# The main-tile PEER query projections moved from fp32 matmuls to three-product float32r matmuls, with ScalarE and VectorE splitting each weight block into high and low parts

A Trainium2 kernel in raw Bass, reviewed for correctness before it was run.

## The reference

~~~python
import jax, jax.numpy as jnp
from jax import lax
import numpy as np
D_MODEL = 1024
BATCH = 1
SEQ = 512
DEPTH = 1
DEC_BATCH = 8
DEC_SEQ = 8
PAST_LEN = 1024
PAGE_SIZE = 128
MIX_DIM = D_MODEL
ATTN_DIM = MIX_DIM // 2
CONV_CH = MIX_DIM - ATTN_DIM
HEAD_DIM = 64
N_HEADS = ATTN_DIM // HEAD_DIM
N_KV_HEADS = 2
GQA_GROUP = N_HEADS // N_KV_HEADS
KV_DIM = N_KV_HEADS * HEAD_DIM
WINDOW = 128
ATTN_BLOCK = WINDOW
CONV_WIDTH = 31
IN_DIM = ATTN_DIM + 2 * KV_DIM + 2 * CONV_CH
SPLITS = [ATTN_DIM, ATTN_DIM + KV_DIM, ATTN_DIM + 2 * KV_DIM, ATTN_DIM + 2 * KV_DIM + CONV_CH]
PEER_HEADS = 8
N_KEYS = 128
N_EXPERTS = N_KEYS * N_KEYS
PEER_TOPK = 16
PEER_QDIM = 256
PEER_HALF = PEER_QDIM // 2
PEER_CHUNK = 128
EPS = 1e-6
NEG = -1e30
kernel_name = "hymba_swa_sink_conformer_peer_step"
def rms_norm(x, g):
    xf = x.astype(jnp.float32)
    y = xf * lax.rsqrt(jnp.mean(xf * xf, axis=-1, keepdims=True) + EPS)
    return (y * g.astype(jnp.float32)).astype(x.dtype)
def layer_norm(x, g, b):
    xf = x.astype(jnp.float32)
    mu = jnp.mean(xf, axis=-1, keepdims=True)
    var = jnp.mean(jnp.square(xf - mu), axis=-1, keepdims=True)
    y = (xf - mu) * lax.rsqrt(var + EPS)
    return (y * g.astype(jnp.float32) + b.astype(jnp.float32)).astype(x.dtype)
def _project(xn, w_in, q_g, k_g):
    lead = xn.shape[:-1]
    z = xn @ w_in
    q, k, v, val, gate = jnp.split(z, SPLITS, axis=-1)
    q = rms_norm(q.reshape(*lead, N_KV_HEADS, GQA_GROUP, HEAD_DIM), q_g)
    k = rms_norm(k.reshape(*lead, N_KV_HEADS, HEAD_DIM), k_g)
    v = v.reshape(*lead, N_KV_HEADS, HEAD_DIM)
    glu = val * jax.nn.sigmoid(gate)
    return q, k, v, glu
def _sink_attend(q, k, v, mask, sinks):
    s = jnp.einsum('...qkgd,...skd->...kgqs', q, k).astype(jnp.float32) * (HEAD_DIM ** -0.5)
    s = jnp.where(mask, s, NEG)
    sink = sinks.astype(jnp.float32).reshape(N_KV_HEADS, GQA_GROUP, 1, 1)
    m = jnp.maximum(jnp.max(s, axis=-1, keepdims=True), sink)
    p = jnp.exp(s - m)
    p = p / (jnp.sum(p, axis=-1, keepdims=True) + jnp.exp(sink - m))
    return jnp.einsum('...kgqs,...skd->...qkgd', p.astype(v.dtype), v)
def _attn_prompt(q, k, v, sinks):
    B, T = q.shape[0], q.shape[1]
    nb = T // ATTN_BLOCK
    qb = q.reshape(B, nb, ATTN_BLOCK, N_KV_HEADS, GQA_GROUP, HEAD_DIM)
    kb = k.reshape(B, nb, ATTN_BLOCK, N_KV_HEADS, HEAD_DIM)
    vb = v.reshape(B, nb, ATTN_BLOCK, N_KV_HEADS, HEAD_DIM)
    prev = lambda t: jnp.concatenate([jnp.zeros_like(t[:, :1]), t[:, :-1]], axis=1)
    kk = jnp.concatenate([prev(kb), kb], axis=2)
    vv = jnp.concatenate([prev(vb), vb], axis=2)
    start = jnp.arange(nb)[:, None, None] * ATTN_BLOCK
    qpos = start + jnp.arange(ATTN_BLOCK)[None, :, None]
    kpos = start + jnp.arange(2 * ATTN_BLOCK)[None, None, :] - ATTN_BLOCK
    mask = (kpos <= qpos) & (kpos > qpos - WINDOW) & (kpos >= 0)
    o = _sink_attend(qb, kk, vv, mask[:, None, None], sinks)
    return o.reshape(B, T, ATTN_DIM)
def _attn_sample(q, k, v, ck, cv, sinks):
    Bd, S = q.shape[0], q.shape[1]
    wb = ck.shape[1]
    kk = jnp.concatenate([ck, k], axis=1)
    vv = jnp.concatenate([cv, v], axis=1)
    qpos = PAST_LEN + jnp.arange(S)[:, None]
    kpos = PAST_LEN - wb + jnp.arange(wb + S)[None, :]
    mask = (kpos <= qpos) & (kpos > qpos - WINDOW)
    o = _sink_attend(q, kk, vv, mask, sinks)
    return o.reshape(Bd, S, ATTN_DIM), kk[:, -wb:], vv[:, -wb:]
def _conv_module(u_padded, w, b, ln_g, ln_b, pw):
    c = lax.conv_general_dilated(u_padded, w[:, None, :], window_strides=(1,), padding='VALID',
                                 dimension_numbers=('NWC', 'WIO', 'NWC'),
                                 feature_group_count=CONV_CH) + b
    return jax.nn.silu(layer_norm(c, ln_g, ln_b)) @ pw
def _merge(a, c, ga, gc, w_out):
    return jnp.concatenate([rms_norm(a, ga), rms_norm(c, gc)], axis=-1) @ w_out
def _peer(xn, wq, keys, u, v):
    lead = xn.shape[:-1]
    xt = xn.reshape(-1, D_MODEL)
    T = xt.shape[0]
    q = (xt @ wq).reshape(T, PEER_HEADS, 2, PEER_HALF).astype(jnp.float32)
    s = jnp.einsum('thpd,hpnd->thpn', q, keys.astype(jnp.float32))
    ts, ti = lax.top_k(s, PEER_TOPK)
    cand_s = (ts[:, :, 0, :, None] + ts[:, :, 1, None, :]).reshape(T, PEER_HEADS, PEER_TOPK * PEER_TOPK)
    cand_i = (ti[:, :, 0, :, None] * N_KEYS + ti[:, :, 1, None, :]).reshape(T, PEER_HEADS, PEER_TOPK * PEER_TOPK)
    best_s, pos = lax.top_k(cand_s, PEER_TOPK)
    idx = jnp.take_along_axis(cand_i, pos, axis=-1)
    gate = jax.nn.softmax(best_s, axis=-1).astype(xn.dtype)
    n_chunks = -(-T // PEER_CHUNK)
    pad = n_chunks * PEER_CHUNK - T
    xc = jnp.pad(xt, ((0, pad), (0, 0))).reshape(n_chunks, PEER_CHUNK, D_MODEL)
    ic = jnp.pad(idx, ((0, pad), (0, 0), (0, 0))).reshape(n_chunks, PEER_CHUNK, PEER_HEADS, PEER_TOPK)
    gc = jnp.pad(gate, ((0, pad), (0, 0), (0, 0))).reshape(n_chunks, PEER_CHUNK, PEER_HEADS, PEER_TOPK)
    def block(args):
        xb, ib, gb = args
        hu = jnp.einsum('chkd,cd->chk', jnp.take(u, ib, axis=0), xb)
        act = jax.nn.gelu(hu, approximate=False) * gb
        return jnp.einsum('chk,chkd->cd', act, jnp.take(v, ib, axis=0))
    out = lax.map(block, (xc, ic, gc)).reshape(-1, D_MODEL)[:T]
    return out.reshape(*lead, D_MODEL)
def setup_inputs(seed: int = 0) -> dict:
    key = jax.random.key(seed)
    ks = jax.random.split(key, 24)
    f32 = jnp.float32
    wbuf = min(WINDOW, PAST_LEN)
    nrm = lambda k, shape, scale: jax.random.normal(k, shape, f32) * scale
    gain = lambda k, shape: 1.0 + 0.02 * jax.random.normal(k, shape, f32)
    return {
        'x_prompt': nrm(ks[0], (BATCH, SEQ, D_MODEL), 1.0),
        'x_sample': nrm(ks[1], (DEC_BATCH, DEC_SEQ, D_MODEL), 1.0),
        'cache_k': nrm(ks[2], (DEPTH, DEC_BATCH, wbuf, N_KV_HEADS, HEAD_DIM), 1.0),
        'cache_v': nrm(ks[3], (DEPTH, DEC_BATCH, wbuf, N_KV_HEADS, HEAD_DIM), 1.0),
        'state_conv': nrm(ks[4], (DEPTH, DEC_BATCH, CONV_WIDTH - 1, CONV_CH), 0.5),
        'norm1_g': gain(ks[5], (DEPTH, D_MODEL)),
        'w_in': nrm(ks[6], (DEPTH, D_MODEL, IN_DIM), D_MODEL ** -0.5),
        'q_norm_g': gain(ks[7], (DEPTH, HEAD_DIM)),
        'k_norm_g': gain(ks[8], (DEPTH, HEAD_DIM)),
        'attn_sinks': nrm(ks[9], (DEPTH, N_HEADS), 0.5),
        'conv_w': nrm(ks[10], (DEPTH, CONV_WIDTH, CONV_CH), CONV_WIDTH ** -0.5),
        'conv_b': nrm(ks[11], (DEPTH, CONV_CH), 0.02),
        'conv_ln_g': gain(ks[12], (DEPTH, CONV_CH)),
        'conv_ln_b': nrm(ks[13], (DEPTH, CONV_CH), 0.02),
        'conv_pw_w': nrm(ks[14], (DEPTH, CONV_CH, CONV_CH), CONV_CH ** -0.5),
        'attn_out_g': gain(ks[15], (DEPTH, ATTN_DIM)),
        'conv_out_g': gain(ks[16], (DEPTH, CONV_CH)),
        'w_out': nrm(ks[17], (DEPTH, MIX_DIM, D_MODEL), MIX_DIM ** -0.5),
        'norm2_g': gain(ks[18], (DEPTH, D_MODEL)),
        'peer_wq': nrm(ks[19], (DEPTH, D_MODEL, PEER_HEADS * PEER_QDIM), D_MODEL ** -0.5),
        'peer_keys': nrm(ks[20], (DEPTH, PEER_HEADS, 2, N_KEYS, PEER_HALF), PEER_HALF ** -0.5),
        'peer_u': nrm(ks[21], (DEPTH, N_EXPERTS, D_MODEL), D_MODEL ** -0.5),
        'peer_v': nrm(ks[22], (DEPTH, N_EXPERTS, D_MODEL), 0.5),
    }
def reference(x_prompt, x_sample, cache_k, cache_v, state_conv, norm1_g, w_in, q_norm_g, k_norm_g,
              attn_sinks, conv_w, conv_b, conv_ln_g, conv_ln_b, conv_pw_w, attn_out_g, conv_out_g,
              w_out, norm2_g, peer_wq, peer_keys, peer_u, peer_v):
    xp, xs = x_prompt, x_sample
    pk, pv, pc, sk, sv, sc = [], [], [], [], [], []
    for l in range(DEPTH):
        xn = rms_norm(xp, norm1_g[l])
        q, k, v, glu = _project(xn, w_in[l], q_norm_g[l], k_norm_g[l])
        a = _attn_prompt(q, k, v, attn_sinks[l])
        zpad = jnp.zeros((xp.shape[0], CONV_WIDTH - 1, CONV_CH), glu.dtype)
        c = _conv_module(jnp.concatenate([zpad, glu], axis=1), conv_w[l], conv_b[l],
                         conv_ln_g[l], conv_ln_b[l], conv_pw_w[l])
        h = xp + _merge(a, c, attn_out_g[l], conv_out_g[l], w_out[l])
        xp = h + _peer(rms_norm(h, norm2_g[l]), peer_wq[l], peer_keys[l], peer_u[l], peer_v[l])
        pk.append(k[:, -WINDOW:])
        pv.append(v[:, -WINDOW:])
        pc.append(glu[:, -(CONV_WIDTH - 1):])
        xn = rms_norm(xs, norm1_g[l])
        q, k, v, glu = _project(xn, w_in[l], q_norm_g[l], k_norm_g[l])
        a, nk, nv = _attn_sample(q, k, v, cache_k[l], cache_v[l], attn_sinks[l])
        u_full = jnp.concatenate([state_conv[l], glu], axis=1)
        c = _conv_module(u_full, conv_w[l], conv_b[l], conv_ln_g[l], conv_ln_b[l], conv_pw_w[l])
        h = xs + _merge(a, c, attn_out_g[l], conv_out_g[l], w_out[l])
        xs = h + _peer(rms_norm(h, norm2_g[l]), peer_wq[l], peer_keys[l], peer_u[l], peer_v[l])
        sk.append(nk)
        sv.append(nv)
        sc.append(u_full[:, -(CONV_WIDTH - 1):])
    return (xp, xs, jnp.stack(pk), jnp.stack(pv), jnp.stack(pc), jnp.stack(sk), jnp.stack(sv), jnp.stack(sc))
_drawn_inputs = setup_inputs
def setup_inputs(seed=0):
    import zlib
    import numpy as np
    out = dict(_drawn_inputs(seed))
    spreads = {}
    factors = {'k_norm_g': 2.861, 'attn_sinks': 3.561, 'conv_ln_b': 2.704}
    for name, (base, spread) in spreads.items():
        noise = np.random.default_rng([zlib.crc32(name.encode()), seed]).standard_normal(out[name].shape)
        drawn = base * np.exp(spread * noise) if base else spread * noise
        out[name] = __import__('jax').numpy.asarray(drawn.astype(out[name].dtype))
    for name, factor in factors.items():
        out[name] = (out[name] * factor).astype(out[name].dtype)
    return out
~~~

## The kernel before

This version passed the check below.

Parts that the change does not touch are left out, as marked.

~~~python
import math
from contextlib import ExitStack
import concourse.bass as bass
from concourse import mybir
ALU = mybir.AluOpType
ACT = mybir.ActivationFunctionType
F32 = mybir.dt.float32
F32R = mybir.dt.float32r
I32 = mybir.dt.int32
U32 = mybir.dt.uint32
BF16 = mybir.dt.bfloat16
AX_X = mybir.AxisListType.X
P = 128
D = 1024
DC = D // P
SEQ = 512
NDB, DS = 8, 8
NS = NDB * DS
T = SEQ + NS
HD = 64
NKV, GQ = 2, 4
NH = NKV * GQ
CC = 4
TAPS = 31
PAD = TAPS - 1
WIN = 128
NEG = -1e30
LOW = -3e38
EPS = 1e-6
PH = 8
NM = 2 * PH
NKEY = 128
TOPK = 16
NPICK = PH * TOPK
NEXP = NKEY * NKEY
RING = 4
HALF = T // 2
DT = 384
GT = T - DT
DTI = DT // P
TA, TB = 3, 4
SLOTS = 7
RAWS = 3
TBLK = 24
NBLK = DT // TBLK
BATCH = 6
ABUF = 3
NBAT = DT // BATCH
JG = 16
NG = NKEY // JG
EP = 4
GL_TILES = (0, 1, 3, 4, 6, 7, 9, 10)
CUTS = ((0, 2, 16), (2, 4, 8), (4, 8, 4), (8, 16, 2))
NCAND = sum((b - a) * n for a, b, n in CUTS)
NROW = 3 * NPICK
UROW = NROW // 2
U_TOP = 17
U_PICK = 15
U_GATE = U_TOP + U_PICK * DTI
U_TAIL = NKEY - 5
def u_at(b):
    return U_GATE + b * (U_TAIL - U_GATE) // NBAT
ROWS_PICK = 21
B_ROW0 = ROWS_PICK * DTI
# ... lines 65 to 69 left out
RANKED = (TA, TB, 0, 1, 2)
ROWS_AFTER = {2: TA, 4: TB}
EXP_AFTER = {7: TA, 15: TB} | {U_TOP + U_PICK * _t + 9: _t for _t in range(DTI)}
KEYS_AFTER = {1: TA, 9: TB} | {U_TOP + U_PICK * _t: _t for _t in range(DTI)}
GELU_AFTER = {44: 0}
GELU_IN_V = {13: 1}
A_ORDER = [_m for _i in range(PH) for _m in (_i, _i + PH)]
# ... lines 77 to 79 left out
COLS = {}
# ... lines 81 to 85 left out
NCOL = _at
BLOCKS = ["K", "Q0", "Q1", "Q2", "Q3", "V"]
for _c in range(CC):
    BLOCKS += [f"val{_c}", f"gate{_c}"]
ROW_WO = len(BLOCKS) + 2
BLOCKS += ["pw0", "pw1"] + [f"woa{_m}" for _m in range(DC)] + [f"wob{_m}" for _m in range(DC)]
BLOCKS += [f"wqb{_m}" for _m in range(8)] + ["pwb0", "pwb1", "wqb8", "wqb9", "wo0", "wo1", "wo2", "wo3", "wqb10"]
BLOCKS += ["wo4", "wo5", "wo6", "wo7"] + [f"wqb{_m}" for _m in range(11, NM)] + [f"wqa{_m}" for _m in A_ORDER]
def block_row(n):
    name = BLOCKS[n]
    if name[:2] == "wo":
        return ROW_WO + int(name[-1])
# ... lines 98 to 100 left out
def block_use(n):
    name = BLOCKS[n]
    if name[:3] == "val":
        return f"glu{2 * int(name[3:])}"
# ... lines 105 to 107 left out
CONV_AT = [0, 1, 2, 3, 5, 6, 8]
TAPS_AT = [0, 4, 8, 12, 16, 20, 24, 28, TAPS]
TILES = [(0, 128), (128, 128), (256, 128), (384, 128), (512, 64)]
# ... lines 111 to 137 left out
def hymba_peer(nc, xT_d, wblk_d, cols_d, maskp_d, masks_d, ident_d, ckT_d, cv_d, state_d, keysT_d, u_d, v_d, uT_d,
# ... lines 139 to 151 left out
    with ExitStack() as ctx:
        def sb(name, shape, dt=F32):
            return ctx.enter_context(nc.sbuf_tensor(name, shape, dt))[:]
        def sem(name):
            return ctx.enter_context(nc.semaphore(name))
        ps = [ctx.enter_context(nc.psum_tensor(f"ps{i}", [P, 1024], F32)) for i in range(4)]
        hT = sb("hT", [P, DC, T])
        with ExitStack() as gemms:
            def eb(name, shape, dt=F32):
                return gemms.enter_context(nc.sbuf_tensor(name, shape, dt))[:]
# ... lines 162 to 165 left out
        with ExitStack() as gates:
            def gb(name, shape, dt=F32):
                return gates.enter_context(nc.sbuf_tensor(name, shape, dt))[:]
            kT3 = gb("kT3", [P, 3, DT])
            A = gb("gA", [P, ABUF, BATCH, NKEY])
            B = gb("gB", [P, ABUF, BATCH, NKEY])
# ... lines 172 to 178 left out
        with ExitStack() as mixer:
            def mb(name, shape, dt=F32):
                return mixer.enter_context(nc.sbuf_tensor(name, shape, dt))[:]
            mg = mb("mg", [P, DC, T])
            AT = mb("AT", [P, CC, DT])
# ... lines 184 to 197 left out
        with ExitStack() as last_loop:
            gel = last_loop.enter_context(nc.sbuf_tensor("gel", [P, EP, 2 * DT], F32))[:]
# ... lines 200 to 202 left out
        with ExitStack() as late:
            def lb(name, shape, dt=F32):
                return late.enter_context(nc.sbuf_tensor(name, shape, dt))[:]
# ... lines 206 to 226 left out
        with ExitStack() as ranking:
            keyx = ranking.enter_context(nc.sbuf_tensor("keyx", [P, 2 * PH * TOPK * TOPK], BF16))[:]
        acc = sb("acc", [P, 2, D])
        ring = sb("ring", [P, SLOTS, D])
        with ExitStack() as routing:
            def rb(name, shape, dt=F32):
                return routing.enter_context(nc.sbuf_tensor(name, shape, dt))[:]
            with ExitStack() as sums:
                cand = sums.enter_context(nc.sbuf_tensor("cand", [P, PH * NCAND], F32))[:]
# ... lines 236 to 247 left out
        ge_d = nc.dram_tensor("gelu_matrix", (NKEY // 2, P, 2 * DT), F32, kind="Internal").ap()
# ... lines 249 to 259 left out
        R = [sem(f"psum_ready{i}") for i in range(8)]
        F = [sem(f"psum_free{i}") for i in range(8)]
        w_in = [sem(f"w_landed{i}") for i in range(RING)]
        x_in = [sem(f"x_landed{c}") for c in range(DC)]
        s_ct = sem("consts_landed")
# ... lines 265 to 294 left out
        s_sqh = sem("sqh_ready")
        s_xn2 = sem("xn2_ready")
        s_top = sem("topk_ready")
        s_l1 = sem("keys_ranked")
        s_mv = sem("tileB_moved")
        s_up = sem("tileB_upper_ready")
        s_xh = sem("xh_ready")
        s_xl = sem("xl_ready")
        s_kf = sem("keys_as_floats")
        s_kx = sem("keys_expanded")
        s_kt3 = sem("picksT_ready")
        g_in = [sem(f"row_landed{i}") for i in range(SLOTS)]
        g_used = sem("row_used")
        s_hu2 = sem("hu_done")
        s_gel = sem("gelu_rows_ready")
        s_ab = sem("onehots_ready")
        s_ag = sem("gates_applied")
        s_gmm = sem("gate_batch_built")
        s_gev = sem("gate_batch_copied")
        s_gst = sem("gate_block_stored")
        r_in = [sem(f"raw_landed{i}") for i in range(RAWS)]
        s_hi = sem("hi_ready")
        s_lo = sem("lo_ready")
        s_hud = sem("hu_dense_ready")
        s_ge = sem("gelu_dense_ready")
        s_ges = [sem(f"gelu_stored{i}") for i in range(2)]
        e_in = [sem(f"gelu_landed{i}") for i in range(EP)]
        s_gl = [sem(f"gates_landed{i}") for i in range(2)]
        s_mu = sem("act_dense_ready")
        s_ah = sem("ah_ready")
        s_al = sem("al_ready")
        s_vd = sem("v_tile_used")
        s_yd = sem("y_dense_copied")
        s_ad = sem("act_chain")
        s_dd = sem("dve_chain")
        s_pd = sem("pool_chain")
        s_y = sem("acc_done")
        s_out = sem("y_stored")
        s_o2 = sem("small_outputs_stored")
        def mid(ap):
            return ap.rearrange("p (b s) -> p b s", b=NDB)
        block = ctx.enter_context(nc.Block())
        @block.sync
        def _(sp):
# ... lines 339 to 352 left out
            def load_block(n):
                if n >= RING:
                    pair, done = use[block_use(n - RING)]
                    sp.wait_ge(R[pair], done)
                if BLOCKS[n][:3] in ("woa", "wob"):
                    cut = (D // 2) * (BLOCKS[n][2] == "b")
                    sp.dma_start(wring[:, n % RING, 0:D // 2],
                                 wblk_d[block_row(n)][:, cut:cut + D // 2]).then_inc(w_in[n % RING], 16)
                else:
                    sp.dma_start(wring[:, n % RING, :], wblk_d[block_row(n)]).then_inc(w_in[n % RING], 16)
            def load_raw(s):
                src = uT_d[s] if s < NKEY else v_d[(s - NKEY) * P:(s - NKEY + 1) * P, :]
# ... lines 365 to 368 left out
            def after_u(n):
                sp.wait_ge(s_lo, n + 1)
                load_raw(n + RAWS)
                if n % 2 == 1 and n >= 3:
                    store_gelu((n - 3) // 2)
            def load_gelu(k):
# ... lines 375 to 441 left out
        def _(pe):
            nblk = [0]
            def take(name):
                for earlier in after[name]:
                    bank, n = use[earlier]
                    pe.wait_ge(F[bank], n)
                return region(name), R[use[name][0]]
            def gemm(name, rhs, kc=DC, cut=0, last=True, made=None, base=0):
                out, ready = take(name)
                n = nblk[0]
                if cut == 0:
                    pe.wait_ge(w_in[n % RING], 16 * (n // RING + 1))
                for k in range(kc):
                    if made is not None:
# ... lines 456 to 463 left out
            def group_gemm(name, src, kc, cut=0, last=True, made=None, base=0):
                out, ready = take(name)
                n = nblk[0]
                if cut == 0:
                    pe.wait_ge(w_in[n % RING], 16 * (n // RING + 1))
                for k in range(kc):
                    if made is not None:
# ... lines 471 to 505 left out
            n = nblk[0]
            pe.wait_ge(w_in[n % RING], 16 * (n // RING + 1))
            for t, (t0, w) in enumerate(TILES):
                for k in range(DC):
# ... lines 510 to 601 left out
            def square_mean(name, m, base, t0, w):
                if m == 0:
                    take(name)
                out, ready = region(name), R[use[name][0]]
                pe.wait_ge(s_sqh, base + m + 1)
                mm = nc.tensor.matmul(out[:, 0:w], on1024[:, :], xn[:, m, t0:t0 + w], start=(m == 0), stop=(m == DC - 1))
                if m == DC - 1:
                    mm.then_inc(ready, 1)
            for m in range(DC - 1):
                square_mean("ms2", m, 0, 0, DT)
                if m + 2 < DC:
                    group_gemm(f"wob{m + 2}", conv_a, CC)
            pe.wait_ge(s_cache, 48)
            pe.wait_ge(s_qk, 7)
            unit_scores(6)
            square_mean("ms2", DC - 1, 0, 0, DT)
            def queries(name, t0, w):
                out, ready = take(name)
                n = nblk[0]
                nblk[0] += 1
                pe.wait_ge(w_in[n % RING], 16 * (n // RING + 1))
                for k in range(DC):
                    if name in ("wqb0", "wqa0"):
                        pe.wait_ge(s_xn2, (t0 > 0) * DC + k + 1)
                    mm = nc.tensor.matmul(out[:, 0:w], wring[:, n % RING, k * P:(k + 1) * P], xn[:, k, t0:t0 + w],
                                          start=(k == 0), stop=(k == DC - 1))
                mm.then_inc(ready, 1)
            def scores(kind, m, tiles):
                pair, n = use[f"wq{kind}{m}"]
                pe.wait_ge(F[pair], n)
                out, ready = take(f"sc{kind}{m}")
                for i, t in enumerate(tiles):
                    t0, w = TILES[t]
                    mm = nc.tensor.matmul(out[0:w, i * P:(i + 1) * P], q2T[:, m % 2, t0:t0 + w], keysT[:, m, :],
                                          start=True, stop=True)
                mm.then_inc(ready, 1)
            def scores_a(k):
                m = A_ORDER[k]
                bank, n = use[f"wqa{m}"]
                pe.wait_ge(F[bank], n)
                out, ready = take(f"sca{m}")
                rows = slice(k % 2 * NS, (k % 2 + 1) * NS)
                nc.tensor.matmul(out[:, 0:P], q2T[:, k % 2, DT:SEQ], keysT[:, m, :], start=True, stop=True)
                nc.tensor.matmul(out[rows, P:2 * P], q2T[:, k % 2, SEQ:T], keysT[:, m, :], start=True,
                                 stop=True).then_inc(ready, 1)
            def token_rows(name, t, src, copies=1):
                t0, w = TILES[t]
                out, ready = take(name)
                for i in range(copies):
                    for c in range(DC):
                        part = out[i * w:(i + 1) * w, c * P:(c + 1) * P]
                        if i:
                            mm = nc.tensor.matmul(part, src[:, c, t0:t0 + w], ident[:, :], start=True, stop=True)
                        else:
                            mm = nc.tensor.transpose(part, src[:, c, t0:t0 + w], ident[:, :])
                mm.then_inc(ready, 1)
            def dense_u(n):
# ... lines 659 to 662 left out
                for c in range(DC):
                    w = slice(c * P, (c + 1) * P)
                    for k, (a, b) in enumerate(((hi, xh), (hi, xl), (lo, xh))):
                        mm = nc.tensor.matmul(out, a[:, n % 2, w], b[:, c, :], start=(c == 0 and k == 0),
                                              stop=(c == DC - 1 and k == 2))
                mm.then_inc(s_hud, 1)
            def sample_scores():
                out, ready = take("SS")
                for b in range(NDB):
                    for g in range(NKV):
                        grp, slot = b // 2, (b % 2) * 2 + g
                        rows = slice(g * HD, (g + 1) * HD)
                        o = out[slot * 32:slot * 32 + 32, (grp // 2) * 512 + (grp % 2) * 192:]
                        q = qS[rows, b * 32:(b + 1) * 32]
                        nc.tensor.matmul(o[:, 0:WIN], q, ckT[rows, b, :], start=True, stop=True)
                        mm = nc.tensor.matmul(o[:, WIN:WIN + NS], q, kT[rows, SEQ:T], start=True, stop=True)
                mm.then_inc(ready, 1)
            def sample_transposes():
                pe.wait_ge(s_p, 9)
                out, ready = take("PTS")
                for grp in range(4):
                    nc.tensor.transpose(out[:, grp * P:(grp + 1) * P], Pb[:, grp * 192:grp * 192 + WIN], ident[:, :])
                    mm = nc.tensor.transpose(out[0:NS, 512 + grp * P:512 + (grp + 1) * P],
                                             Pb[:, grp * 192 + WIN:(grp + 1) * 192], ident[:, :])
                mm.then_inc(ready, 1)
            def sample_values():
                pe.wait_ge(s_pt, 9)
                out, ready = take("OS")
                for b in range(NDB):
                    for g in range(NKV):
                        grp, slot = b // 2, (b % 2) * 2 + g
                        rows = slice(g * HD, (g + 1) * HD)
                        c = grp * P + slot * 32
                        nc.tensor.matmul(out[rows, b * 32:b * 32 + 32], cv[:, b, rows], PTb[:, c:c + 32],
                                         start=True, stop=False)
                        mm = nc.tensor.matmul(out[rows, b * 32:b * 32 + 32], vtok[0:NS, 4, rows],
                                              PTb[0:NS, 512 + c:512 + c + 32], start=False, stop=True)
                mm.then_inc(ready, 1)
            def conv_b(k):
                return mgb[:, CC + k, :]
            def block_b(m):
                queries(f"wqb{m}", 0, DT)
                if m:
                    scores("b", m - 1, range(DTI))
            block_b(0)
            block_b(1)
            unit_transposes(6)
            unit_scores(7)
            block_b(2)
            unit_values(6)
            block_b(3)
            unit_transposes(7)
            sample_scores()
            block_b(4)
            unit_values(7)
            pe.wait_ge(s_conv_b, CC)
            group_means("meanb", lambda k: caccb[:, k, :], CC)
            block_b(5)
            sample_transposes()
            block_b(6)
            group_means("varb", conv_b, CC, s_sqc, base=CC)
            sample_values()
            block_b(7)
# ... lines 726 to 739 left out
            square_mean("ms2b", DC - 1, DC, DT, GT)
            for m in range(12, NM):
                block_b(m)
            for k, m in enumerate(A_ORDER):
                queries(f"wqa{m}", DT, GT)
                if k:
                    scores_a(k - 1)
                else:
                    scores("b", NM - 1, range(DTI))
            scores_a(NM - 1)
            pe.wait_ge(s_xl, DC)
            for m in (NM - 2, NM - 1):
                bank, n = use[f"scb{m}"]
                pe.wait_ge(F[bank], n)
# ... lines 754 to 759 left out
            for t in range(DTI):
                pe.wait_ge(s_top, 2 * (t + 3))
                out, ready = take(f"tr{t}")
                for a in range(3):
                    mm = nc.tensor.transpose(out[:, a * P:(a + 1) * P], ijg[:, t, a, :], ident[:, :])
                mm.then_inc(ready, 1)
            for t in (TA, TB):
# ... lines 767 to 802 left out
        def _(act):
# ... lines 804 to 835 left out
            p = ready("V")
            nc.scalar.activation(vtok[:, 0:4, :], p[:, 0:512].rearrange("p (a b) -> p a b", a=4), ACT.Copy).then_inc(s_v, 1)
            nc.scalar.activation(vtok[0:NS, 4, :], p[0:NS, 512:640], ACT.Copy).then_inc(s_v, 1)
            act.wait_ge(s_v, 2)
            act.sem_inc(F[use["V"][0]], 1)
# ... lines 841 to 849 left out
            def unit_transposed(u):
# ... lines 851 to 856 left out
                if u:
                    bank, n = use[f"O{u - 1}"]
                    act.wait_ge(R[bank], n)
                nc.scalar.activation(o, v, ACT.Copy).then_inc(s_pt, 1)
                act.wait_ge(s_pt, u + 1)
                act.sem_inc(F[use[f"PT{u}"][0]], 1)
# ... lines 863 to 883 left out
            def pointwise_out(name, copy, square, w, base):
                for c in range(CC):
                    p = ready(f"{name}{c}")[:, 0:w]
                    nc.scalar.activation(copy(c), p, ACT.Copy).then_inc(s_craw, 1)
                    nc.scalar.activation(square(c), p, ACT.Square).then_inc(s_sqcr, 1)
                    act.wait_ge(s_sqcr, base + c + 1)
# ... lines 890 to 894 left out
            def high(s):
                act.wait_ge(r_in[s % RAWS], 16 * (s // RAWS + 1))
                nc.scalar.activation(hi[:, s % 2, :], raw[:, s % RAWS, :], ACT.Copy).then_inc(s_hi, 1)
            act.wait_ge(s_at, 6)
            for c in range(CC):
# ... lines 900 to 910 left out
            for m in range(DC):
                act.wait_ge(s_xn2, m + 1)
                nc.scalar.activation(xh[:, m, :], xn[:, m, 0:DT], ACT.Copy).then_inc(s_xh, 1)
            def query_out(name, m, t0, w, before):
                p = ready(name)
                if before:
                    pair, n = use[before]
                    act.wait_ge(R[pair], n)
                nc.scalar.activation(q2T[:, m % 2, t0:t0 + w], p[:, 0:w], ACT.Copy).then_inc(F[use[name][0]], 1)
            def score_out(m):
                p = ready(f"scb{m}")
                if m >= 2:
                    act.wait_ge(s_l1, m - 1)
                nc.scalar.activation(sm[:, m % 2, :, :], p[:, 0:DT].rearrange("p (a b) -> p a b", a=DTI),
                                     ACT.Copy).then_inc(F[use[f"scb{m}"][0]], 1)
            def score_out_a(k):
                name = f"sca{A_ORDER[k]}"
                rows = slice(k % 2 * NS, (k % 2 + 1) * NS)
                p = ready(name)
                act.wait_ge(s_l1, NM + k - 1)
                nc.scalar.activation(sm[:, k % 2, 0, :], p[:, 0:P], ACT.Copy)
                nc.scalar.activation(sm[rows, k // 2 % 2, 1, :], p[rows, P:2 * P], ACT.Copy).then_inc(F[use[name][0]], 1)
            def token_rows(name, t, dst, copies=1):
                w = TILES[t][1] * copies
                p = ready(name)
                nc.scalar.activation(dst[0:w, t - TA, :], p[0:w, :], ACT.Copy).then_inc(F[use[name][0]], 1)
            def expand_keys(t):
                act.wait_ge(s_kf, RANKED.index(t) + 1)
                n = 2 * heads(t) * TOPK
                nc.scalar.activation(first(keyx, "l k", l=n, k=TOPK),
                                     keyf[:, 0:n].unsqueeze(2).broadcast_to([P, n, TOPK]), ACT.Copy).then_inc(s_kx, 1)
            def gate_exp(t):
                act.wait_ge(s_top, 2 * RANKED.index(t) + 1)
                g = ijg[:, t, 2, 0:heads(t) * TOPK]
                nc.scalar.activation(g, g, ACT.Exp).then_inc(s_ex, 1)
            def step(n):
                act.wait_ge(s_hud, n + 1)
                k = n // 2
                if k >= 2 and n % 2 == 0:
                    act.wait_ge(s_ges[k % 2], 16 * (k // 2))
                nc.scalar.activation(gest[:, k % 2, (n % 2) * DT:(n % 2 + 1) * DT],
                                     ps[3][:, (n % 2) * 512:(n % 2) * 512 + DT], ACT.Gelu).then_inc(s_ge, 1)
                high(n + 2)
                if n in EXP_AFTER:
                    gate_exp(EXP_AFTER[n])
                if n in KEYS_AFTER:
                    expand_keys(KEYS_AFTER[n])
            def gelu_rows(t):
                act.wait_ge(s_hu2, t + 1)
                v = hu[:, t, 0:NPICK // (t + 1)]
                nc.scalar.activation(v, v, ACT.Gelu).then_inc(s_gel, 1)
            def sample_transposed():
                p = ready("PTS")
                bank, n = use["O7"]
                act.wait_ge(R[bank], n)
                link(nc.scalar.activation(PTb[:, 0:512], p[:, 0:512], ACT.Copy))
                nc.scalar.activation(PTb[0:NS, 512:1024], p[0:NS, 512:1024], ACT.Copy).then_inc(s_pt, 1)
                act.wait_ge(s_pt, 9)
                act.sem_inc(F[use["PTS"][0]], 1)
            def block_b(m):
                query_out(f"wqb{m}", m, 0, DT, f"scb{m - 2}" if m >= 2 else None)
                if m:
                    score_out(m - 1)
            unit_exps(6)
            block_b(0)
            block_b(1)
            unit_transposed(6)
            block_b(2)
            unit_exps(7)
            block_b(3)
            unit_transposed(7)
            exps(8, 4, lambda j: Pb[:, j * 192:(j + 1) * 192], None, 0)
            block_b(4)
            squares(lambda c: mgb[:, CC + c, :], lambda c: caccb[:, c, :], s_dm, CC, s_sqc)
            block_b(5)
            sample_transposed()
            block_b(6)
            root("varb", rsb[:, 1, :], GT)
            swish(lambda c: caccb[:, c, :], CC)
            act.wait_ge(s_at, 9)
            for c in range(CC):
                nc.scalar.activation(mgb[:, c, :], ATb[:, c, :], ACT.Square).then_inc(s_sqa, 1)
            block_b(7)
# ... lines 994 to 1004 left out
            root("ms2b", rsb[:, 0, :], GT)
            for m in range(12, NM):
                block_b(m)
            for k, m in enumerate(A_ORDER):
                query_out(f"wqa{m}", k, DT, GT, f"sca{A_ORDER[k - 2]}" if k >= 2 else None)
                if k:
                    score_out_a(k - 1)
                else:
                    score_out(NM - 1)
                if k in (NM - 8, NM - 6):
                    high((k - (NM - 8)) // 2)
            score_out_a(NM - 1)
            for n in range(U_TOP):
                step(n)
# ... lines 1019 to 1022 left out
            for t in range(DTI):
                p = ready(f"tr{t}")
                nc.scalar.activation(kT3[:, :, t * P:(t + 1) * P], p[:, 0:3 * P].rearrange("p (a b) -> p a b", a=3),
                                     ACT.Copy).then_inc(s_kt3, 1)
                act.wait_ge(s_kt3, t + 1)
                act.sem_inc(F[use[f"tr{t}"][0]], 1)
            for t in (TA, TB):
                token_rows(f"ht{t}", t, acc)
            def apply_gates(b):
                act.wait_ge(s_ab, 2 * b + 1)
                for t in range(BATCH):
                    tok = b * BATCH + t
                    ins = nc.scalar.activation(A[:, b % ABUF, t, :], A[:, b % ABUF, t, :], ACT.Copy,
                                               scale=kT3[:, 2, tok:tok + 1])
                ins.then_inc(s_ag, 1)
            apply_gates(0)
            for b in range(NBAT):
# ... lines 1040 to 1047 left out
                src = ps[b % ABUF][:, :].rearrange("p (a c) -> p a c", a=2)[:, :, 0:3 * NKEY].rearrange(
                    "p a (t j) -> p a t j", t=3)
                nc.scalar.activation(dst, src, ACT.Copy).then_inc(s_gev, 1)
                if b in GELU_AFTER:
                    gelu_rows(GELU_AFTER[b])
# ... lines 1053 to 1056 left out
            for n in range(NKEY):
# ... lines 1058 to 1062 left out
                act.wait_ge(s_mu, n + 1)
                nc.scalar.activation(ah[:, n % 2, :], mt[:, n % 2, :], ACT.Copy).then_inc(s_ah, 1)
            act.wait_ge(s_vd, NKEY)
            act.wait_ge(g_used, NROW)
            for t in range(DTI):
                nc.scalar.activation(ring[:, t, 0:512], ps[t][:, 0:512], ACT.Copy).then_inc(s_yd, 1)
        @block.gpsimd
        def _(pool):
# ... lines 1071 to 1093 left out
        def _(dve):
# ... lines 1095 to 1169 left out
            def unit_max(u):
                k0 = 0 if u // 2 else WIN
                p = ready(f"S{u}")
                S = Pb.rearrange("p (j k) -> p j k", j=GQ)[:, :, k0:]
# ... lines 1174 to 1239 left out
            def centred(name, dst, base):
                p = ready(name)
                for c in range(CC):
                    d = dst(c)
                    nc.vector.tensor_tensor(d, d, p[:, 0:d.shape[1]], ALU.subtract).then_inc(s_dm, 1)
                dve.wait_ge(s_dm, base + CC)
                dve.sem_inc(F[use[name][0]], 1)
# ... lines 1247 to 1267 left out
            def x_low(c):
                dve.wait_ge(s_xh, c + 1)
                nc.vector.tensor_tensor(xl[:, c, :], xn[:, c, 0:DT], xh[:, c, :].bitcast(F32),
                                        ALU.subtract).then_inc(s_xl, 1)
            def low(s):
                dve.wait_ge(s_hi, s + 1)
                nc.vector.tensor_tensor(lo[:, s % 2, :], raw[:, s % RAWS, :], hi[:, s % 2, :].bitcast(F32),
                                        ALU.subtract).then_inc(s_lo, 1)
            centred("mean", lambda c: cacc[:, c, :], 0)
            rstd("msA", rs[:, 0, 0:DT])
# ... lines 1278 to 1286 left out
            conv_b(12)
            conv_b(13)
            for m in range(1, DC):
                attn_added(m)
            conv_b(14)
            conv_b(15)
            for m in range(DC):
                bank, n = use[f"woa{m}"]
                dve.wait_ge(F[bank], n)
                h_added("wob", m, 0, 0, DT)
                if m < 6:
                    conv_b(16 + m)
            rstd("ms2", rs[:, 0, 0:DT])
            for c in range(DC):
                second_norm(c, 0, DT, rs[:, 0, 0:DT])
            def rank(s, v, x):
                link(nc.vector.max(v[:, 0:8], s))
                link(nc.vector.max_index(x[:, 0:8], v[:, 0:8], s))
                link(nc.vector.match_replace(s, v[:, 0:8], s, LOW))
                link(nc.vector.max(v[:, 8:16], s))
                link(nc.vector.max_index(x[:, 8:16], v[:, 8:16], s))
            def ranks_b(*ms):
                for m in ms:
                    bank, n = use[f"scb{m}"]
                    dve.wait_ge(F[bank], n)
                    for t in range(DTI):
                        rank(sm[:, m % 2, t, :], tsv[:, t, m, :], tsi[:, t, m, :])
                    dve.sem_inc(s_l1, 1)
            def ranks_a(k):
                m = A_ORDER[k]
                bank, n = use[f"sca{m}"]
                dve.wait_ge(F[bank], n)
                rank(sm[:, k % 2, 0, :], tsv[:, TA, m, :], tsi[:, TA, m, :])
                if k % 2:
                    rank(sm[:, k // 2 % 2, 1, :], tsv[:, TB, k // 2, :], tsi[:, TB, k // 2, :])
                dve.sem_inc(s_l1, 1)
            def picks(t, lows, rows=()):
                n = RANKED.index(t)
                H = heads(t)
                lists = 2 * H
                lows = list(lows)
                rows = list(rows)
                share = len(lows), len(rows)
                def pause():
                    if lows:
                        low(lows.pop(0))
                    while rows and len(rows) * share[0] > len(lows) * share[1]:
                        row(rows.pop(0))
                keys = first(keyf, "a h k", a=2, h=H, k=TOPK)
# ... lines 1336 to 1348 left out
                steps = (lambda h, s: nc.vector.max(best[:, h, 0:8], s),
# ... lines 1350 to 1352 left out
                         lambda h, s: nc.vector.max_index(place[:, h, 8:16], best[:, h, 8:16], s))
                for a, step in enumerate(steps):
                    for h in range(H):
                        ins = step(h, sums_[:, h, :])
# ... lines 1357 to 1361 left out
                nc.vector.tensor_tensor(g3, best, best[:, :, 0:1].broadcast_to([P, H, TOPK]),
                                        ALU.subtract).then_inc(s_top, 1)
                assert t not in EXP_AFTER.values() or lows[0] - 1 == [n for n in EXP_AFTER if EXP_AFTER[n] == t][0]
                band, off, shift, mask = (first(bc[:, i], "h k", h=H, k=TOPK) for i in range(4))
                both = first(bu, "a h k", a=2, h=H, k=TOPK)
                link(nc.vector.tensor_single_scalar(band, place, 4, ALU.logical_shift_right))
                link(nc.vector.tensor_scalar(band, band, 1, 0, ALU.subtract, ALU.max))
                nc.vector.tensor_tensor(mask, c15.unsqueeze(1).broadcast_to([P, H, TOPK]), band, ALU.logical_shift_right)
                nc.vector.scalar_tensor_tensor(out=off, in0=band, scalar=-16, in1=place, op0=ALU.mult, op1=ALU.add)
# ... lines 1371 to 1417 left out
                    activations(1, NPICK // 2)
                dve.wait_ge(g_in[r % SLOTS], 16 * (r // SLOTS + 1))
                if r < UROW:
                    nc.vector.tensor_tensor_reduce(got, got, xtok[:, t, :], 1.0, 0.0, ALU.mult, ALU.add,
                                                   hu[:, t, c:c + 1]).then_inc(g_used, 1)
                else:
                    dve.wait_ge(g_used, r)
                    nc.vector.scalar_tensor_tensor(out=acc[:, t, :], in0=got, scalar=hu[:, t, c:c + 1],
                                                   in1=acc[:, t, :], op0=ALU.mult, op1=ALU.add).then_inc(g_used, 1)
                if r == NPICK - 1 or r == UROW - 1:
                    dve.wait_ge(g_used, r + 1)
                    dve.sem_inc(s_hu2, 1)
            def activations(t, n):
                dve.wait_ge(s_gel, t + 1)
                link(nc.vector.tensor_tensor(hu[:, t, 0:n], hu[:, t, 0:n], ijg[:, TA + t, 2, 0:n], ALU.mult))
            unit_max(6)
            conv_b(22)
            conv_b(23)
            unit_div(6)
            for c in range(DC):
                x_low(c)
            ranks_b(0)
            unit_max(7)
            ranks_b(1)
            unit_div(7)
            unit_out(6)
            ranks_b(2)
            p = ready("SS")
            bank, n = use["PT7"]
            dve.wait_ge(R[bank], n)
            S = Pb[:, 0:768].rearrange("p (j k) -> p j k", j=4)
            bank, n = use["SS"]
            for half in range(2):
                ins = nc.vector.scalar_tensor_tensor(
                    out=S[:, 2 * half:2 * half + 2, :],
                    in0=p[:, half * 512:half * 512 + 384].rearrange("p (j k) -> p j k", j=2), scalar=HD ** -0.5,
                    in1=masks[:, 2 * half:2 * half + 2, :], op0=ALU.mult, op1=ALU.add)
            ins.then_inc(F[bank], 1)
            dve.wait_ge(F[bank], n)
            softmax_max(8, S, 4, col("sinks").broadcast_to([P, 4]))
            softmax_div(8, S, 4, WIN + NS)
            unit_out(7)
            centred("meanb", lambda c: caccb[:, c, :], CC)
# ... lines 1461 to 1483 left out
            for c in range(DC):
                second_norm(c, DT, GT, rsb[:, 0, :])
            ranks_b(*range(11, NM))
            for k in range(NM):
                ranks_a(k)
                if k in (NM - 6, NM - 4):
                    low((k - (NM - 6)) // 2)
            link(nc.vector.memset(c15[:, :], 15))
            link(nc.vector.tensor_copy(iotax, cols[:, COLS["iota"]:COLS["iota"] + TOPK].unsqueeze(2).broadcast_to(
# ... lines 1493 to 1524 left out
            for n in range(NKEY):
# ... lines 1526 to 1538 left out
                nc.vector.tensor_tensor(al[:, n % 2, :], mt[:, n % 2, :], ah[:, n % 2, :].bitcast(F32),
                                        ALU.subtract).then_inc(s_al, 1)
                for r in rows[1:]:
                    row(r)
# ... lines 1543 to 1552 left out
_OUTS = [("y", (T, D)), ("pk", (P, WIN)), ("pv", (WIN, P)), ("pc", (P, CC, PAD)), ("sk", (P, NDB, WIN)),
         ("sv", (WIN, NDB, P)), ("sc", (P, CC, NDB, PAD))]
def kernel(**inputs):
# ... lines 1556 to 1576 left out
    cols = [vec(i["norm1_g"]), vec(i["norm2_g"]), vec(i["attn_out_g"][0][feat.reshape(-1)]), vec(i["conv_out_g"]),
            np.tile(i["q_norm_g"][0], 2)[:, None], np.tile(i["k_norm_g"][0], 2)[:, None], vec(i["conv_b"]),
# ... lines 1579 to 1601 left out
    args = [nc.dram_tensor(f"in_{k}", a.shape, mybir.dt.from_np(a.dtype), kind="ExternalInput").ap()
            for k, a in arrays.items()]
    args.append(nc.dram_tensor("gate_matrix", (NBLK, P, NKEY, TBLK), F32, kind="Internal").ap())
    args += [nc.dram_tensor(f"out_{k}", s, F32, kind="ExternalOutput").ap() for k, s in _OUTS]
# ... lines 1606 to 1614 left out
~~~

## The change

The PEER query projections for the first 384 tokens ran as plain fp32 matmuls. From head block `Q_SPLIT` = 2 on, each weight block is split into a rounded float32r part and its residue, and the query becomes hi·xh + hi·xl + lo·xh, reusing the `xh` and `xl` already built for the dense expert product. ScalarE makes `hi` two blocks ahead inside `block_b`, and VectorE makes `lo` ahead of the ranking. The idle double buffers `hi` and `lo` hold the result, so TensorE does three float32r passes instead of a full fp32 product.

~~~diff
--- before.py
+++ after.py
@@ -39,8 +39,9 @@
 GT = T - DT
 DTI = DT // P
 TA, TB = 3, 4
 SLOTS = 7
+Q_SPLIT = 2
 RAWS = 3
 TBLK = 24
 NBLK = DT // TBLK
 BATCH = 6
@@ -312,8 +313,10 @@
         s_gmm = sem("gate_batch_built")
         s_gev = sem("gate_batch_copied")
         s_gst = sem("gate_block_stored")
         r_in = [sem(f"raw_landed{i}") for i in range(RAWS)]
+        s_qh = sem("query_hi_ready")
+        s_ql = sem("query_lo_ready")
         s_hi = sem("hi_ready")
         s_lo = sem("lo_ready")
         s_hud = sem("hu_dense_ready")
         s_ge = sem("gelu_dense_ready")
@@ -625,8 +628,19 @@
                         pe.wait_ge(s_xn2, (t0 > 0) * DC + k + 1)
                     mm = nc.tensor.matmul(out[:, 0:w], wring[:, n % RING, k * P:(k + 1) * P], xn[:, k, t0:t0 + w],
                                           start=(k == 0), stop=(k == DC - 1))
                 mm.then_inc(ready, 1)
+            def split_queries(m):
+                out, ready = take(f"wqb{m}")
+                nblk[0] += 1
+                pe.wait_ge(s_xl, DC)
+                pe.wait_ge(s_ql, m - Q_SPLIT + 1)
+                for c in range(DC):
+                    w = slice(c * P, (c + 1) * P)
+                    for k, (a, b) in enumerate(((hi, xh), (hi, xl), (lo, xh))):
+                        mm = nc.tensor.matmul(out[:, 0:DT], a[:, m % 2, w], b[:, c, :], start=(c == 0 and k == 0),
+                                              stop=(c == DC - 1 and k == 2))
+                mm.then_inc(ready, 1)
             def scores(kind, m, tiles):
                 pair, n = use[f"wq{kind}{m}"]
                 pe.wait_ge(F[pair], n)
                 out, ready = take(f"sc{kind}{m}")
@@ -700,9 +714,12 @@
                 mm.then_inc(ready, 1)
             def conv_b(k):
                 return mgb[:, CC + k, :]
             def block_b(m):
-                queries(f"wqb{m}", 0, DT)
+                if m >= Q_SPLIT:
+                    split_queries(m)
+                else:
+                    queries(f"wqb{m}", 0, DT)
                 if m:
                     scores("b", m - 1, range(DTI))
             block_b(0)
             block_b(1)
@@ -966,10 +983,16 @@
                 link(nc.scalar.activation(PTb[:, 0:512], p[:, 0:512], ACT.Copy))
                 nc.scalar.activation(PTb[0:NS, 512:1024], p[0:NS, 512:1024], ACT.Copy).then_inc(s_pt, 1)
                 act.wait_ge(s_pt, 9)
                 act.sem_inc(F[use["PTS"][0]], 1)
+            def split_high(m):
+                n = BLOCKS.index(f"wqb{m}")
+                act.wait_ge(w_in[n % RING], 16 * (n // RING + 1))
+                nc.scalar.activation(hi[:, m % 2, :], wring[:, n % RING, :], ACT.Copy).then_inc(s_qh, 1)
             def block_b(m):
                 query_out(f"wqb{m}", m, 0, DT, f"scb{m - 2}" if m >= 2 else None)
+                if m + Q_SPLIT < NM:
+                    split_high(m + Q_SPLIT)
                 if m:
                     score_out(m - 1)
             unit_exps(6)
             block_b(0)
@@ -1304,10 +1327,17 @@
                 link(nc.vector.max_index(x[:, 0:8], v[:, 0:8], s))
                 link(nc.vector.match_replace(s, v[:, 0:8], s, LOW))
                 link(nc.vector.max(v[:, 8:16], s))
                 link(nc.vector.max_index(x[:, 8:16], v[:, 8:16], s))
+            def split_low(m):
+                n = BLOCKS.index(f"wqb{m}")
+                dve.wait_ge(s_qh, m - Q_SPLIT + 1)
+                nc.vector.tensor_tensor(lo[:, m % 2, :], wring[:, n % RING, :], hi[:, m % 2, :].bitcast(F32),
+                                        ALU.subtract).then_inc(s_ql, 1)
             def ranks_b(*ms):
                 for m in ms:
+                    if m + Q_SPLIT + 1 < NM:
+                        split_low(m + Q_SPLIT + 1)
                     bank, n = use[f"scb{m}"]
                     dve.wait_ge(F[bank], n)
                     for t in range(DTI):
                         rank(sm[:, m % 2, t, :], tsv[:, t, m, :], tsi[:, t, m, :])
@@ -1435,8 +1465,9 @@
             conv_b(23)
             unit_div(6)
             for c in range(DC):
                 x_low(c)
+            split_low(Q_SPLIT)
             ranks_b(0)
             unit_max(7)
             ranks_b(1)
             unit_div(7)
~~~

## The check

The check is the build for the chip, then a run in the instruction-level simulator with its race detector on. The run must end, and the outputs must be finite and agree with the reference within bounds. The ways it can end:

A. it passes
B. a data race: two accesses to the same memory (SBUF, PSUM or DRAM) that nothing orders, a PSUM bank conflict among them
C. a semaphore race: a wait that different increments can meet, or an increment or clear that is not ordered with a wait and can change what the wait sees
D. deadlock or hang: instructions wait on each other for ever, whether the build finds the cycle, the simulator stops, or the run times out
E. NaN or inf turns up in an output or on the way
F. wrong values: finite, but they differ from the reference by more than the check allows
G. a read of memory that was never written or still holds another tile's data, or an access out of bounds
H. the build refuses the kernel: no space, an operand or instruction that the hardware rules do not allow, or a check of the builder such as low-precision accumulation
I. the chip stops the program with an error

## The review, before the run

**Ordering of the new data path.**
- `hi[:, m % 2]` is rewritten by `split_high(m)` in ScalarE's `block_b(m-2)`. This comes after `query_out` has waited for PE's product m-2. That product had waited on `s_ql`, so VectorE had finished with the slot too. Safe.
- `lo[:, m % 2]` is rewritten after `dve.wait_ge(s_qh, m - Q_SPLIT + 1)`, which carries the same order. Safe.
- `wring` now has ScalarE and VectorE as readers. The chain `s_qh` → `s_ql` → PE → `R` → `load_block(n + RING)` covers both. Safe.
- The later `high(0)` and `low(0)` come after `query_out("wqb15")`. Safe.

**Counts.** `split_high` runs for m = 2..15 in `block_b(0..13)`. `split_low` runs once explicitly, then for 3..15 from `ranks_b(0..12)`. Both semaphores reach 14, and PE's last wait is 14. `nblk` still advances once per block, and `BLOCKS.index` agrees with it.

**Shapes and numerics.** `out[:, 0:DT]` is 384 fp32 columns, inside one bank, with one start and one stop. The three products match `dense_u`. The dropped lo·xl term is tiny, so only a near tie in the top-k could move.

**Progress, the doubtful part.** ScalarE now waits inside `block_b(m)` for weight block wqb{m+2} to land. The ring has four slots, and `load_block(n)` waits until PE has finished block n-4. Let wqb0 be block i:
- wqb2..wqb7 are contiguous, so wqb{m+2} needs only wqb{m-2} or an earlier block. Fine.
- wqb8 is i+10 (after pwb0 and pwb1) and needs wqb6, which is finished by `query_out(6)`. Fine.
- wqb9 is i+11 and needs wqb7. Fine.
- wqb10 is i+16, because wo0..wo3 stand before it. It needs block i+12, which is **wo0**.

So ScalarE in `block_b(8)`, straight after `query_out(8)`, stops at `act.wait_ge(w_in[n % RING], 16 * (n // RING + 1))` until PE has finished wo0. PE consumes wqb8, wqb9 and then wo0.

The wo0 product is one projection over the merged attention and convolution channels of the last 192 tokens. Its inputs need both output norms. The convolution norm needs the pwb products, ScalarE's squares from `pointwise_out`, a PE mean, a ScalarE `root`, and VectorE scaling.

wqb8 and wqb9 look placed between pwb and wo0 to fill PE during that chain. The variance step shows the pattern: PE takes `group_means("varb", ...)` after `block_b(6)`, and ScalarE calls `root("varb", ...)` after its own `block_b(6)`. If the convolution root likewise follows ScalarE's `block_b(8)`, there is a cycle: ScalarE waits for wqb10, SP waits for wo0, PE waits for the scaled merge, and the merge waits for a root queued behind ScalarE's wait.

The wait also stands in front of `score_out(m - 1)`. VectorE's `ranks_b(7)` would hang if it precedes the merge scaling. The same shape returns in `block_b(9)`: wqb11 is i+21 and needs wo4, which PE reaches only after `block_b(10)`. Before the change only PE waited for wqb10, after wo3, so the short ring was harmless.

The exact ScalarE lines between `block_b(7)` and `root("ms2b")` are not shown. A pass needs every ScalarE contribution to wo0 to come before `block_b(8)`, which would be an awkward schedule.

**Second doubt, memory overlay.** `hi` and `lo` were first written in the wqa loop, after tile B's mixing. They are now written from `block_b(0)`, while Pb, PTb, caccb and mgb are live. The SBUF regions are overlaid through nested ExitStacks, and the placement of `hi` and `lo` is not shown. If they share bytes with a mixer buffer and nothing orders the accesses, a race would show up first.

**Earlier waits.** PE's `block_b(j)` now needs the start of `ranks_b(j-3)`. For j = 2..5 the visible VectorE order satisfies this. The placement of `ranks_b(3)` to `ranks_b(10)` is hidden.

Least trusted place: `split_high(m + Q_SPLIT)` in `block_b(8)`, against the ring order wo0..wo3, wqb10.

Chances: A 0.17, B 0.14, C 0.01, D 0.61, E 0.01, F 0.03, G 0.01, H 0.01, I 0.01.

Forecast: D

## The result

The version deadlocked.

~~~text
DeadlockException: Deadlock detected!
simulate(): machine quiescent with 18 timeline(s) still parked — deadlock:
  core 0 I-11999: parked on SemWait { wait: SyncWait { sync_type: semaphore, id: 161, ant_name: Some("topk_ready"), wait_mode: sem_ge_imm, wait_value: Some(2), wait_reg: None }, receive_overhead_ns: 8 }
  core 0 I-14650: parked on SemWait { wait: SyncWait { sync_type: semaphore, id: 188, ant_name: Some("query_hi_ready"), wait_mode: sem_ge_imm, wait_value: Some(9), wait_reg: None }, receive_overhead_ns: 7 }
  core 0 I-14652: parked on DeviceAcquire { device: Engine { engine: DVE, component: WAIT_STAGE }, role: OTHER, parts: DeviceParts { mask: 65535, mode: 0 } }
  core 0 I-14654: parked on DeviceAcquire { device: Engine { engine: DVE, component: WAIT_STAGE }, role: OTHER, parts: DeviceParts { mask: 65535, mode: 0 } }
  core 0 I-14656: parked on DeviceAcquire { device: Engine { engine: DVE, component: WAIT_STAGE }, role: OTHER, parts: DeviceParts { mask: 65535, mode: 0 } }
  core 0 I-14658: parked on DeviceAcquire { device: Engine { engine: DVE, component: WAIT_STAGE }, role: OTHER, parts: DeviceParts { mask: 65535, mode: 0 } }
  core 0 I-14660: parked on DeviceAcquire { device: Engine { engine: DVE, component: WAIT_STAGE }, role: OTHER, parts: DeviceParts { mask: 65535, mode: 0 } }
  core 0 I-14662: parked on DeviceAcquire { device: Engine { engine: DVE, component: WAIT_STAGE }, role: OTHER, parts: DeviceParts { mask: 65535, mode: 0 } }
  core 0 I-14664: parked on DeviceAcquire { device: Engine { engine: DVE, component: WAIT_STAGE }, role: OTHER, parts: DeviceParts { mask: 65535, mode: 0 } }
  core 0 I-14666: parked on DeviceAcquire { device: Engine { engine: DVE, component: WAIT_STAGE }, role: OTHER, parts: DeviceParts { mask: 65535, mode: 0 } }
  core 0 I-14674: parked on DeviceAcquire { device: Engine { engine: DVE, component: ISSUE_QUEUE }, role: OTHER, parts: DeviceParts { mask: 65535, mode: 0 } }
  core 0 I-178: parked on SemWait { wait: SyncWait { sync_type: semaphore, id: 107, ant_name: Some("psum_ready7"), wait_mode: sem_ge_imm, wait_value: Some(9), wait_reg: None }, receive_overhead_ns: 0 }
  core 0 I-2430: parked on SemWait { wait: SyncWait { sync_type: semaphore, id: 115, ant_name: Some("psum_free7"), wait_mode: sem_ge_imm, wait_value: Some(8), wait_reg: None }, receive_overhead_ns: 12 }
  core 0 I-9940: parked on SemWait { wait: SyncWait { sync_type: semaphore, id: 116, ant_name: Some("w_landed0"), wait_mode: sem_ge_imm, wait_value: Some(208), wait_reg: None 
~~~

## The repair

A later version passed the same check. Against the failing version:

~~~diff
--- before.py
+++ after.py
@@ -34,19 +34,19 @@
 NPICK = PH * TOPK
 NEXP = NKEY * NKEY
 RING = 4
 HALF = T // 2
 DT = 384
 GT = T - DT
 DTI = DT // P
 TA, TB = 3, 4
 SLOTS = 7
-Q_SPLIT = 2
+SPLIT = (2, 3, 4, 5, 6, 7, 8, 9, 12, 13, 14, 15)
 RAWS = 3
 TBLK = 24
 NBLK = DT // TBLK
 BATCH = 6
 ABUF = 3
 NBAT = DT // BATCH
 JG = 16
 NG = NKEY // JG
 EP = 4
@@ -627,19 +627,19 @@
                     if name in ("wqb0", "wqa0"):
                         pe.wait_ge(s_xn2, (t0 > 0) * DC + k + 1)
                     mm = nc.tensor.matmul(out[:, 0:w], wring[:, n % RING, k * P:(k + 1) * P], xn[:, k, t0:t0 + w],
                                           start=(k == 0), stop=(k == DC - 1))
                 mm.then_inc(ready, 1)
             def split_queries(m):
                 out, ready = take(f"wqb{m}")
                 nblk[0] += 1
                 pe.wait_ge(s_xl, DC)
-                pe.wait_ge(s_ql, m - Q_SPLIT + 1)
+                pe.wait_ge(s_ql, SPLIT.index(m) + 1)
                 for c in range(DC):
                     w = slice(c * P, (c + 1) * P)
                     for k, (a, b) in enumerate(((hi, xh), (hi, xl), (lo, xh))):
                         mm = nc.tensor.matmul(out[:, 0:DT], a[:, m % 2, w], b[:, c, :], start=(c == 0 and k == 0),
                                               stop=(c == DC - 1 and k == 2))
                 mm.then_inc(ready, 1)
             def scores(kind, m, tiles):
                 pair, n = use[f"wq{kind}{m}"]
                 pe.wait_ge(F[pair], n)
@@ -709,19 +709,19 @@
                         c = grp * P + slot * 32
                         nc.tensor.matmul(out[rows, b * 32:b * 32 + 32], cv[:, b, rows], PTb[:, c:c + 32],
                                          start=True, stop=False)
                         mm = nc.tensor.matmul(out[rows, b * 32:b * 32 + 32], vtok[0:NS, 4, rows],
                                               PTb[0:NS, 512 + c:512 + c + 32], start=False, stop=True)
                 mm.then_inc(ready, 1)
             def conv_b(k):
                 return mgb[:, CC + k, :]
             def block_b(m):
-                if m >= Q_SPLIT:
+                if m in SPLIT:
                     split_queries(m)
                 else:
                     queries(f"wqb{m}", 0, DT)
                 if m:
                     scores("b", m - 1, range(DTI))
             block_b(0)
             block_b(1)
             unit_transposes(6)
             unit_scores(7)
@@ -984,20 +984,20 @@
                 nc.scalar.activation(PTb[0:NS, 512:1024], p[0:NS, 512:1024], ACT.Copy).then_inc(s_pt, 1)
                 act.wait_ge(s_pt, 9)
                 act.sem_inc(F[use["PTS"][0]], 1)
             def split_high(m):
                 n = BLOCKS.index(f"wqb{m}")
                 act.wait_ge(w_in[n % RING], 16 * (n // RING + 1))
                 nc.scalar.activation(hi[:, m % 2, :], wring[:, n % RING, :], ACT.Copy).then_inc(s_qh, 1)
             def block_b(m):
                 query_out(f"wqb{m}", m, 0, DT, f"scb{m - 2}" if m >= 2 else None)
-                if m + Q_SPLIT < NM:
-                    split_high(m + Q_SPLIT)
+                if m + 2 in SPLIT:
+                    split_high(m + 2)
                 if m:
                     score_out(m - 1)
             unit_exps(6)
             block_b(0)
             block_b(1)
             unit_transposed(6)
             block_b(2)
             unit_exps(7)
             block_b(3)
@@ -1324,25 +1324,26 @@
                 second_norm(c, 0, DT, rs[:, 0, 0:DT])
             def rank(s, v, x):
                 link(nc.vector.max(v[:, 0:8], s))
                 link(nc.vector.max_index(x[:, 0:8], v[:, 0:8], s))
                 link(nc.vector.match_replace(s, v[:, 0:8], s, LOW))
                 link(nc.vector.max(v[:, 8:16], s))
                 link(nc.vector.max_index(x[:, 8:16], v[:, 8:16], s))
             def split_low(m):
                 n = BLOCKS.index(f"wqb{m}")
-                dve.wait_ge(s_qh, m - Q_SPLIT + 1)
+                dve.wait_ge(s_qh, SPLIT.index(m) + 1)
                 nc.vector.tensor_tensor(lo[:, m % 2, :], wring[:, n % RING, :], hi[:, m % 2, :].bitcast(F32),
                                         ALU.subtract).then_inc(s_ql, 1)
             def ranks_b(*ms):
                 for m in ms:
-                    if m + Q_SPLIT + 1 < NM:
-                        split_low(m + Q_SPLIT + 1)
+                    for k in {0: (2, 3), 10: (12, 13)}.get(m, (m + 3,)):
+                        if k in SPLIT and m != 9:
+                            split_low(k)
                     bank, n = use[f"scb{m}"]
                     dve.wait_ge(F[bank], n)
                     for t in range(DTI):
                         rank(sm[:, m % 2, t, :], tsv[:, t, m, :], tsi[:, t, m, :])
                     dve.sem_inc(s_l1, 1)
             def ranks_a(k):
                 m = A_ORDER[k]
                 bank, n = use[f"sca{m}"]
                 dve.wait_ge(F[bank], n)
@@ -1460,19 +1461,18 @@
             def activations(t, n):
                 dve.wait_ge(s_gel, t + 1)
                 link(nc.vector.tensor_tensor(hu[:, t, 0:n], hu[:, t, 0:n], ijg[:, TA + t, 2, 0:n], ALU.mult))
             unit_max(6)
             conv_b(22)
             conv_b(23)
             unit_div(6)
             for c in range(DC):
                 x_low(c)
-            split_low(Q_SPLIT)
             ranks_b(0)
             unit_max(7)
             ranks_b(1)
             unit_div(7)
             unit_out(6)
             ranks_b(2)
             p = ready("SS")
             bank, n = use["PT7"]
             dve.wait_ge(R[bank], n)
~~~

## Why

**The fault.** It lies in these added lines of ScalarE's program:

- `if m + Q_SPLIT < NM:` / `split_high(m + Q_SPLIT)`, which run inside `block_b(m)`
- `act.wait_ge(w_in[n % RING], 16 * (n // RING + 1))`, inside `split_high`

ScalarE now waits two query blocks ahead for a weight block to land, and it has work of its own queued behind that wait. `RING` is 4, so `load_block(n)` waits until block n − 4 has been used, and for wqb10 that older block is not a query block.

**The arithmetic.** Counting `BLOCKS` from 0:

| Blocks | Index |
|---|---|
| wqb0–wqb7 | 32–39 |
| pwb0, pwb1 | 40, 41 |
| wqb8, wqb9 | 42, 43 |
| wo0–wo3 | 44–47 |
| wqb10 | 48 |

For wqb10, 48 % 4 = 0 and 16 · (48 // 4 + 1) = 208. The tool prints `w_landed0` with `wait_value: Some(208)`. `load_block(48)` must first see block 44 finished, and block 44 is wo0.

**Places in code order.**
- ScalarE, `block_b(8)`: `query_out(8)`, then `split_high(10)` (parked), then `score_out(7)` and everything later.
- VectorE, `ranks_b(7)`: `split_low(10)` comes first and waits for `s_qh` ≥ 10 − 2 + 1 = 9. The tool prints `query_hi_ready` with 9. The waits on `WAIT_STAGE` and `ISSUE_QUEUE` are Vector instructions behind it.
- TensorE: wqb8 is done, since `query_out(8)` passed. wo0 is still unfinished, and wqb9 may be too. It is parked on `psum_free7` ≥ 8.
- SP: parked on `psum_ready7` ≥ 9. Loads up to 46 depend on blocks no later than wqb8, so it stands at load 47 (needs wqb9) or 48 (needs wo0).

Engines are assigned here by instruction numbers, which rise in the order the engine programs are written.

**The cycle.** ScalarE waits for SP's load of wqb10. SP waits for a TensorE product at or before wo0. TensorE waits for the eighth release counted on `psum_free7`. In the code shown only ScalarE and VectorE raise `F`. A ScalarE free lies behind `split_high(10)`. A VectorE free lies behind `split_low(10)`, which itself waits for `split_high(10)`. The ring closes either way. `topk_ready` ≥ 2 is a bystander, since VectorE raises it later, in `picks`.

**The repair.** `SPLIT = (2, 3, 4, 5, 6, 7, 8, 9, 12, 13, 14, 15)` leaves out 10 and 11. With `if m + 2 in SPLIT:`, `if m in SPLIT:` and the `if k in SPLIT` test, ScalarE and VectorE no longer wait ahead for wqb10, and TensorE takes it as a plain product. This cures the cycle, at the price of two blocks left in fp32.

Block 11 has the same shape: index 53, which needs block 49, wo4. The failing run never got that far, so whether it alone would hang is not run.

`{0: (2, 3), 10: (12, 13)}` with `m != 9` moves `split_low(12)` from `ranks_b(9)` to `ranks_b(10)`. wqb12 has index 54 and needs wo5, so the move keeps VectorE from waiting early. Whether it is needed is not run.

`SPLIT.index(m) + 1` keeps the counts right now that numbers are skipped. Moving `split_low(2)` into `ranks_b(0)` changes no order and has nothing to do with the fault.

**Not settled.** The evidence does not say which product held bank 7, which engine would have freed it, or whether TensorE stood at wqb9, at wo0 or between them.

## On a chip

It would hang a chip too, because these are real semaphore waits in in-order engine programs. The Trainium skill's "Debugging Trainium Hangs" gives unsatisfiable semaphore waits as a usual cause of hangs, ending in `NRT_TIMEOUT` or status 1204. No chip run is shown.

## The review in hindsight

The forecast was right. The deciding step was to count ring positions for each early wait instead of accepting the regular lead of two: "wqb10 is i+16, because wo0..wo3 stand before it. It needs block i+12, which is **wo0**." The tool's 208 on `w_landed0` is exactly the landing of wqb10.

The closing link was guessed less well. The review sent the cycle, with a stated "if", through the convolution `root` and the scaled merge, with TensorE waiting for its operand. The log shows TensorE waiting for a PSUM bank to be freed.

For VectorE the review wrote that `ranks_b(7)` "would hang if it precedes the merge scaling", reasoning from `score_out(m - 1)`. A more direct edge was in the changed code: `split_low(10)` is the first thing in `ranks_b(7)` and waits for `split_high(10)`. The review's edge, through `score_out(7)`, stops VectorE one wait later in the same `ranks_b(7)`. Either edge puts both engines that free PSUM in the code shown behind the same load, and either leaves the case resting on the lines left out.

The second doubt, shared bytes under `hi` and `lo`, is not mentioned in the printed tool text, and the repaired version keeps the early writes and passes.

## What to carry to other kernels

When an engine gains an early wait on a ring of loaded blocks, compute for every trip which older block must be finished before that load can start. A fixed lead in one numbering need not be a fixed lead in the ring's order once other blocks are interleaved. Then list what the waiting engine still has queued behind that wait, and what any engine that waits for that work has queued in turn. If the older block needs any of it, a PSUM release included, the program hangs.
